# A change to a kernel

A Trainium2 kernel in raw Bass. Each change is traced through the code before it is run; then its result is given, and at the end why.

## The inputs

From the reference program:

~~~python
D_MODEL = 1024
BATCH = 1
SEQ = 256
DEPTH = 2
N_MIXERS = 2
RET_QK_DIM = 256
RET_HEADS = D_MODEL // RET_QK_DIM
RET_V_DIM = 2 * RET_QK_DIM
RET_QK = RET_HEADS * RET_QK_DIM
RET_V = RET_HEADS * RET_V_DIM
RET_CHUNK = 128
ROPE_BASE = 10000.0
DILATED_PAIRS = ((128, 1), (512, 4), (2048, 16))
ATT_GROUPS = 3
ATT_HEAD_DIM = 64
ATT_HEADS = D_MODEL // ATT_HEAD_DIM
ATT_GROUP_W = ATT_HEADS * ATT_HEAD_DIM
BAND_BLOCK = 128
NUM_BUCKETS = 32
MAX_DISTANCE = 2048
D_FF = ((8 * D_MODEL + 3 * 256 - 1) // (3 * 256)) * 256
DEEPNORM_ALPHA = (2 * DEPTH) ** 0.25
DEEPNORM_BETA = (8 * DEPTH) ** -0.25
LN_EPS = 1e-5
GN_EPS = 1e-5
GRID_W = 64
CTX_LEN = 256
N_EVEN = (DEPTH + 1) // 2
N_ODD = DEPTH // 2
C_HYENA = D_MODEL // 2
C_NA = D_MODEL - C_HYENA
NA_HEAD_DIM = 32
NA_HEADS = C_NA // NA_HEAD_DIM
NA_WIN_R = 8
NA_WIN_C = 16
NA_QB = 16
NA_BAND = NA_QB + NA_WIN_C
HYENA_ORDER = 2
HYENA_SHORT = 3
HYENA_EMB = 33
HYENA_BANDS = (HYENA_EMB - 1) // 2
HYENA_FILTER_HID = 64
def setup_inputs(seed=0):
    out = dict(first_inputs(seed))
    for name, value in second_inputs(seed + 1).items():
        if name != "x":
            out[name + "_2"] = value
    return out
def setup_inputs(seed=0):
    import zlib
    import numpy as np
    out = dict(_drawn_inputs(seed))
    spreads = {}
    factors = {'rel_bias': 2.976,
     'hy_f_b1_2': 2.698,
     'hy_f_b2_2': 2.713,
     'hy_f_freq_2': 8.0,
     'na_rpb_2': 2.863,
     'b_router_2': 2.837,
     'final_g_2': 8.535,
     'hy_short_b_2': 2.808}
    for name, (base, spread) in spreads.items():
        noise = np.random.default_rng([zlib.crc32(name.encode()), seed]).standard_normal(out[name].shape)
        drawn = base * np.exp(spread * noise) if base else spread * noise
        out[name] = __import__('jax').numpy.asarray(drawn.astype(out[name].dtype))
    for name, factor in factors.items():
        out[name] = (out[name] * factor).astype(out[name].dtype)
    return out
~~~

## The kernel

This version passes the check below. Parts that the changes do not touch are left out, as marked.

~~~python
from contextlib import ExitStack
import numpy as np
import concourse.bass as bass
from concourse import mybir
F32 = mybir.dt.float32
ALU = mybir.AluOpType
ACT = mybir.ActivationFunctionType
AX_X = mybir.AxisListType.X
P = 128
T = 256
TT = T // P
D = 1024
KD = D // P
# ... lines 14 to 18 left out
ITEMS = 12
SLOT = 2048
BANK = 512
NEG = -1.0e30
RH, RDK, RDV = 4, 256, 512
AG, AH, AHD = 3, 16, 64
BUCKETS, MAX_DIST = 32, 2048
ROWS_W = 384
DILATIONS = ((128, 1), (512, 4), (2048, 16))
HC = 512
NH, NHD = 16, 32
# ... lines 30 to 63 left out
class At:
    def __init__(self, i=None, e=None):
        self.i, self.e = i, e
    def plus(self, value, per_i, per_e=0):
        if self.i is not None:
            value = value + self.i * per_i
        if self.e is not None:
            value = value + self.e * per_e
        return value
HERE = At()
class Signal:
    def __init__(self, sem, stages, credits=0):
        self.sem = sem
        self.base = {}
        total = credits
        for name, count in stages:
            self.base[name] = total
# ... lines 81 to 86 stand in the diff
        def sb(name, shape, dt=F32):
            return ctx.enter_context(nc.sbuf_tensor(name, shape, dt))
        def sem(name):
            return ctx.enter_context(nc.semaphore(name))
        FR = mybir.dt.float32r
        raw3 = sb("raw3", [P, RING, SLOT])
        w_hi = sb("w_hi", [P, SPLIT, HALF], FR)
        w_lo = sb("w_lo", [P, SPLIT, HALF], FR)
        x_hi = sb("x_hi", [P, KD, T], FR)
        x_lo = sb("x_lo", [P, KD, T], FR)
        h_hi = sb("h_hi", [P, KD, T], FR)
        h_lo = sb("h_lo", [P, KD, T], FR)
        x_tok = sb("x_tok", [P, TT, D])
        work = sb("work", [P, TT, D])
        hid = sb("hid", [P, 2304])
# ... lines 102 to 113 left out
        router_lo = sb("router_lo", [P, KD, EXPERTS], FR)
        route = sb("route", [P, TT, 4, EXPERTS])
        over = sb("over", [P, 4, EXPERTS])
        item_pos = sb("item_pos", [P, TT, ITEMS])
        item_gate = sb("item_gate", [P, TT, ITEMS])
        table_f = sb("table_f", [P, ITEMS])
        table = sb("table", [P, ITEMS], mybir.dt.int32)
        pairs = sb("pairs", [P, 2, EXPERTS, EXPERTS])
# ... lines 122 to 127 stand in the diff
        def carve(at, *shape):
            n = int(np.prod(shape))
            assert at + n <= BIG
            v = big[:, at:at + n]
            if len(shape) == 1:
                return v
            names = "abcd"[:len(shape)]
            kw = {k: s for k, s in zip(names[1:], shape[1:])}
            return v.rearrange(f"p ({' '.join(names)}) -> p {' '.join(names)}", **kw)
# ... lines 137 to 145 left out
        r_tmp = carve(19200, 2, T)
        r_y = carve(0, TT, RH * RDV)
        ada_raw = carve(8192, ADA_SLOTS, SLOT)
# ... lines 149 to 160 stand in the diff
        b_rows = carve(1024, ROWS_W)
        y_k = carve(0, 2, 2, 2, HC)
        y_dft = carve(4096, 4, 2, T)
# ... lines 164 to 206 left out
        split_free = sem("split_free")
# ... lines 208 to 212 left out
        bias_in = [sem(f"bias_in{i}") for i in range(2)]
# ... lines 214 to 233 left out
        PROJ = [("ret_in", 24), ("att_in", 36), ("w_in", 16), ("four_a", 8), ("four_y", 4)]
        proj_saved = Signal(sem("proj_saved"), PROJ, credits=6)
# ... lines 236 to 238 left out
        silu_done = Signal(sem("silu_done"), GLU, credits=1)
        h_ready = Signal(sem("h_ready"), GLU)
        h_turned = Signal(sem("h_turned"), GLU)
        h_high = Signal(sem("h_high"), GLU)
        h_cut = Signal(sem("h_cut"), GLU, credits=1)
# ... lines 244 to 260 left out
        HEADS = [("att", 2 * AH), ("nat", 2 * NH)]
        scored = Signal(sem("scored"), HEADS)
        negmax = Signal(sem("negmax"), HEADS)
        probs = Signal(sem("probs"), HEADS)
        probs_t = Signal(sem("probs_t"), HEADS)
# ... lines 266 to 271 stand in the diff
        router_cut = sem("router_cut")
        selg_ready = sem("selg_ready")
        conv_f, conv_y, conv_t, conv_out = sem("conv_f"), sem("conv_y"), sem("conv_t"), sem("conv_out")
# ... lines 275 to 278 left out
        def used(stage, n):
            return SPLIT + 2 * (FIRST_BLOCK[stage] + n) + 2
        block = ctx.enter_context(nc.Block())
        @block.sync
        def _(sp):
            def load(stage, n, src, at=HERE):
                b = FIRST_BLOCK[stage] + n
                if b < RING:
                    pass
                elif b < FIRST_BLOCK["moe"]:
                    sp.wait_ge(split_ready, at.plus(2 * (b - RING) + 2, 12))
                elif n < RING_E and at.e is None:
                    sp.wait_ge(split_ready, 2 * (b - n))
                    if n == 0:
                        sp.wait_ge(x_ready.sem, x_ready.after("m2", 1))
                else:
                    sp.wait_ge(split_ready, at.plus(2 * (b - RING_E) + 2, 12, 84))
                k = src.shape[1]
                sp.dma_start(raw(SLOT_OF[b]).rearrange("p (k w) -> p k w", k=k), src
                             ).then_inc(landed[SLOT_OF[b]], 16)
            def wide(w, c0, half):
                return w.rearrange("(k p) n -> p k n", p=P)[:, 4 * half:4 * half + 4, bass.ds(c0, 512)]
            def narrow(w, c0):
                return w.rearrange("(k p) n -> p k n", p=P)[:, :, bass.ds(c0, 256)]
# ... lines 303 to 329 left out
            for b in range(12):
                if b >= ADA_SLOTS:
                    sp.wait_ge(ada_used, b - ADA_SLOTS + 1)
# ... lines 333 to 337 left out
            for b in range(16):
                load("ret_in", 8 + b, wide(a["ret_w_in"], 2048 + (b // 2) * 512, b % 2))
            for b in range(8):
                load("ret_out", b, down(a["ret_w_out"], 2 * b))
            def ffn(stage, layer):
                up = a["ffn_w_up"][layer, :, :]
                dn = a["ffn_w_down"][layer, :, :]
                load_glu(stage, 5, (narrow(up, 2560), narrow(up, FFN + 2560), down(dn, 20)),
# ... lines 346 to 357 stand in the diff
            for b in range(10):
                load("w_in", b, narrow(a["w_in_2"], b * 256))
            for b in range(2):
                load("w_in", 10 + b, wide(a["w_in_2"], 2560, b))
            for b in range(4):
                load("mix_out", b, down(a["w_mix_out_2"], 2 * b))
            load_glu("ffn2", 5, (narrow(a["ffn_w1_2"], 2560), narrow(a["ffn_w3_2"], 2560), down(a["ffn_w2_2"], 20)),
                     lambda j, half: wide(a["ffn_w1_2"], j * 512, half),
# ... lines 366 to 377 left out
            sp.wait_ge(table_ready, 1)
# ... lines 379 to 382 left out
            for b in range(AHEAD):
                sp.wait_ge(split_ready, count * 84 + (2 * (FIRST_BLOCK["moe"] + b - RING_E) + 2))
                sp.dma_start(raw(b).rearrange("p (k w) -> p k w", k=4), w1[:, 0:4, 0:512]).then_inc(landed[b], 16)
# ... lines 386 to 390 left out
        def _(pool):
# ... lines 392 to 401 left out
            def link(ins):
                steps[0] += 1
                ins.then_inc(ada_step, 1)
                pool.wait_ge(ada_step, steps[0])
# ... lines 406 to 433 left out
            def load_gate(hl, used_by):
# ... lines 435 to 437 left out
                bias = a["b_ada_2"][hl // 2, (hl % 2) * 3072 + 2048:(hl % 2) * 3072 + 3072]
                pool.dma_start(ln_gb[:, 1, :], bias.partition_broadcast(P)).then_inc(ln_in, 16)
# ... lines 440 to 450 left out
            pool.dma_start(b_mask[0:AG * AH, :], a["rel_mask"]).then_inc(aux["bias_consts"], 16)
            pool.wait_ge(ada_ready, 1)
            modulation(1)
            pool.wait_ge(rows_saved, 1)
            pool.dma_start(rows_dram, b_rows[0:AG * AH, :]).then_inc(aux["rows_out"], 16)
            load_ln(2)
# ... lines 457 to 463 stand in the diff
            load_ln(3)
            save_gate(0)
            save_gate(1)
            pool.wait_ge(fm_saved.sem, fm_saved.after("att", 3))
# ... lines 468 to 481 left out
            for h in range(NH):
                if h >= 2:
                    pool.wait_ge(scored.sem, scored.after("nat", 2 * (h - 2) + 1))
                for r in range(2):
                    at = h * 15 * 31 + (WIN_R - 4 + r) * 31 + WIN_C - GRID_W
                    pool.dma_start(n_bias[64 * r:64 * r + 64, h % 2, :].rearrange("p (r c) -> p r c", c=GRID_W),
                                   bass.AP(a["na_rpb_2"].tensor, at, [[1, GRID_W], [31, 6], [1, GRID_W]])
                                   ).then_inc(bias_in[h % 2], 16)
                if h == 0:
                    pool.wait_ge(aux["n_mask"], 16)
                pool.wait_ge(bias_in[h % 2], 16 * (AH // 2) + 32 * (h // 2 + 1))
# ... lines 493 to 504 left out
        def _(pe):
            mm = nc.tensor.matmul
# ... lines 507 to 510 left out
            def cut_block(stage, n, at=HERE):
                return [[v.rearrange("p (k w) -> p k w", k=4) for v in half_block(stage, n, h, at)] for h in range(2)]
            def mm3(dst, lhs, rhs, start, stop):
                mm(dst, lhs[0], rhs[0], start=start, stop=False)
                mm(dst, lhs[0], rhs[1], start=False, stop=False)
                return mm(dst, lhs[1], rhs[0], start=False, stop=stop)
            def x_tile(k, t):
                return x_hi[:, k, t * P:(t + 1) * P], x_lo[:, k, t * P:(t + 1) * P]
            def x_all(k):
                return x_hi[:, k, :], x_lo[:, k, :]
            def column_tile(w, k, cols):
                return w[k // 4][0][:, k % 4, cols], w[k // 4][1][:, k % 4, cols]
# ... lines 523 to 532 left out
            def project_wide(stage, n, g, tiles, free=True, at=HERE):
                base = PROJ_BASE[stage]
                for t in range(len(tiles)):
                    pe.wait_ge(proj_saved.sem, at.plus(base + g + t + 1, 6))
                for q in range(4):
                    hi, lo = (v.rearrange("p (k w) -> p k w", k=2) for v in half_block(stage, n + q // 2, q % 2, at))
                    for t, tile in enumerate(tiles):
                        for k in range(2):
                            kk = 2 * q + k
                            last = mm3(ps[:, 2 + (base + g + t) % 6, :], tile(kk), (hi[:, k, :], lo[:, k, :]),
                                       kk == 0, kk == KD - 1)
                    last.then_inc(split_free, 1)
            def accumulate(stage, n, lhs, k0, start, stop, at=HERE, tiles=TT):
                for k in range(2):
                    hi, lo = half_block(stage, n, k, at)
# ... lines 548 to 555 left out
            def glu(stage, units, odd, tiles, lhs, at=HERE, per_item=0, after_second=None,
# ... lines 557 to 559 left out
                def columns(n, q0, bank, at):
                    for q in (q0, q0 + 1):
                        hi, lo = (v.rearrange("p (k w) -> p k w", k=2) for v in half_block(stage, n, q % 2, at))
# ... lines 563 to 662 left out
            tok_tiles = [lambda k, t=t: x_tile(k, t) for t in range(TT)]
# ... lines 664 to 666 left out
            for h in range(RH):
# ... lines 668 to 677 left out
                for t in range(TT):
                    bank = 1 + (2 * h + t) % 4
# ... lines 680 to 691 left out
            for part in range(2):
                transposes(f"ret{part}", r_y[:, :, part * D:(part + 1) * D], KD, first_bank=4)
                pe.wait_ge(fm_saved.sem, fm_saved.after(f"ret{part}", 3))
                for b in range(4 * part, 4 * part + 4):
                    accumulate("ret_out", b, x_tile, 2 * (b % 4), b == 0, b == 7)
            def first_block_ffn(xa, stage):
# ... lines 698 to 700 left out
                glu(stage, 5, True, TT, x_tile)
# ... lines 702 to 705 left out
            mm(ps[0:AG * AH, 7, 0:ROWS_W], b_tab[0:BUCKETS, 0:AG * AH], b_hot[0:BUCKETS, :],
               start=True, stop=True).then_inc(rows_ready, 1)
            transposes("x2", x_tok, KD)
# ... lines 709 to 728 stand in the diff
                    if h:
                        pe.wait_ge(probs.sem, probs.after(stage, u - 2))
                    scores(h, it).then_inc(scored.sem, 1)
                score(0, 0)
                score(0, 1)
                for h in range(nh):
                    for it in range(2):
                        u = 2 * h + it
                        pe.wait_ge(probs.sem, probs.after(stage, u))
                        if h:
                            pe.wait_ge(probs_fm.sem, probs_fm.after(stage, u - 2))
                        for q in range(n_tr[it]):
                            last = nc.tensor.transpose(psf[:, pt_bank[it] * BANK + q * P:pt_bank[it] * BANK + (q + 1) * P],
                                                       probs_of(it)[:, q * P:(q + 1) * P], ident)
                        last.then_inc(probs_t.sem, 1)
                        if h + 1 < nh:
                            score(h + 1, it)
                    for it in range(2):
                        u = 2 * h + it
                        pe.wait_ge(probs_fm.sem, probs_fm.after(stage, u))
                        if h:
# ... lines 750 to 777 stand in the diff
            for b in range(4):
                accumulate("att_out", b, x_tile, 2 * b, b == 0, b == 3)
            first_block_ffn("x3", "ffn1")
# ... lines 781 to 784 left out
            mm(ps[0:HID, 0, 0:T], y_w12[0:EMB, 0, :], y_feat[0:EMB, :], start=True, stop=True).then_inc(hy_pe, 1)
            pe.wait_ge(hy_act, 1)
            mm(ps[0:HID, 1, 0:T], y_w12[0:HID, 1, :], y_arg[0:HID, 2, :], start=True, stop=True).then_inc(hy_pe, 1)
# ... lines 788 to 800 left out
            for o in range(2):
                pe.wait_ge(hy_dve, 13 + o)
                for part in range(2):
                    for f in range(2):
                        bank = 4 * (o % 2) + 2 * part + f
# ... lines 806 to 818 left out
            g0 = PROJ_BASE["w_in"]
            g = g0
            for b in range(10):
# ... lines 822 to 826 left out
                for f in range(2):
                    wf = [column_tile(w, k, slice(f * P, (f + 1) * P)) for k in range(KD)]
                    dst = ps[:, 2 + (g + f) % 6, 0:T] if wide_k else ps[:, 2 + g % 6, f * T:(f + 1) * T]
# ... lines 830 to 946 left out
            def scatter(nth):
                pe.wait_ge(yc_ready, nth + 1)
                for t in range(TT):
                    for half in range(2):
                        bank = (2, 3, 5, 7)[2 * t + half]
# ... lines 952 to 973 left out
        def _(act):
            steps = [0]
            def link(ins):
                steps[0] += 1
                ins.then_inc(act_step, 1)
                act.wait_ge(act_step, steps[0])
            def ahead(stage, n, at=HERE):
                b = FIRST_BLOCK[stage] + n + AHEAD
                act.wait_ge(landed[SLOT_OF[b]],
                            at.plus(LANDING[b], 32 if b < FIRST_BLOCK["moe"] else 16, 112))
                for h in range(2):
                    m = 2 * (b) + h
# ... lines 986 to 995 stand in the diff
                    act.wait_ge(modulated.sem, modulated.after(stage, q))
                    nc.scalar.activation(hi[:, 2 * q:2 * q + 2, :], mod_tmp[:, 2 * q:2 * q + 2, :], ACT.Copy
                                         ).then_inc(fm_hi.sem, 1)
# ... lines 999 to 1009 left out
            def glu(stage, units, odd, tiles, at=HERE, per_item=0, before_last=None):
                def high(u, at, width=4):
                    act.wait_ge(h_turned.sem, at.plus(h_turned.after(stage, u), 1, per_item))
                    src = psf[:, 6 * BANK:6 * BANK + width * tiles * P].rearrange("p (f t) -> p f t", f=width)
                    nc.scalar.activation(h_hi[:, 0:width, 0:tiles * P], src, ACT.Copy).then_inc(h_high.sem, 1)
                def silu(u, n, at, width=512):
                    act.wait_ge(split_free, at.plus(used(stage, n), 12, 84))
# ... lines 1017 to 1049 left out
            g0 = PROJ_BASE["ret_in"]
            for b in range(8):
                ahead("ret_in", b)
                act.wait_ge(split_free, used("ret_in", b))
                nc.scalar.activation(r_raw[:, b, :, :].rearrange("p f t -> p (f t)"), ps[:, 2 + (g0 + b) % 6, :],
                                     ACT.Copy).then_inc(proj_saved.sem, 1)
            for nb in range(8):
                ahead("ret_in", 8 + 2 * nb)
                ahead("ret_in", 9 + 2 * nb)
                act.wait_ge(split_free, used("ret_in", 8 + 2 * nb + 1))
                for t in range(TT):
                    dst = (r_v if nb < 4 else r_gate)[:, t, (nb % 4) * BANK:(nb % 4 + 1) * BANK]
                    nc.scalar.activation(dst, ps[:, 2 + (g0 + 8 + 2 * nb + t) % 6, :],
                                         ACT.Copy if nb < 4 else ACT.Silu).then_inc(proj_saved.sem, 1)
# ... lines 1064 to 1070 left out
            save_fm("ret1", 4, first_bank=4)
# ... lines 1072 to 1074 left out
            ahead("ret_out", 7)
            save_fm("x1", 4)
            glu("ffn0", 5, True, TT)
# ... lines 1078 to 1103 stand in the diff
                        u = 2 * h + it
                        act.wait_ge(negmax.sem, negmax.after(stage, u))
                        if h:
                            act.wait_ge(probs_t.sem, probs_t.after(stage, u - 2))
# ... lines 1108 to 1116 stand in the diff
            ahead("att_out", 3)
            save_fm("x3", 4)
            glu("ffn1", 5, True, TT)
# ... lines 1120 to 1141 left out
            for b in range(10):
                ahead("w_in", b)
                act.wait_ge(split_free, used("w_in", b))
                if b < 8:
                    dst = z_raw[:, 2 * b:2 * b + 2, :] if b < 6 else n_q[:, 2 * (b - 6):2 * (b - 6) + 2, :]
                    nc.scalar.activation(dst.rearrange("p f t -> p (f t)"), ps[:, 2 + g % 6, :], ACT.Copy,
                                         scale=1.0 if b < 6 else NHD ** -0.5).then_inc(proj_saved.sem, 1)
# ... lines 1149 to 1201 left out
            with act.Fori(0, count) as e:
                at = At(None, e)
                def next_high():
                    act.wait_ge(split_free, at.plus(used("moe", 37), 0, 84))
                    item_high(e + 2)
                glu("moe", 7, False, 1, at, per_item=7, before_last=next_high)
                act.wait_ge(split_free, at.plus(used("moe", 41), 0, 84))
# ... lines 1209 to 1211 left out
                nc.scalar.activation(m_selt, ps[:, 7, 0:T], ACT.Copy).then_inc(yc_ready, 1)
            rms("fin", x_tok, x_of("moe", 0))
        @block.vector
        def _(dve):
            V = nc.vector
            steps = [0]
            def link(ins):
                steps[0] += 1
                ins.then_inc(dve_step, 1)
                dve.wait_ge(dve_step, steps[0])
            V.memset(stat[:, 5:6], 0.0).then_inc(split_free, SPLIT)
# ... lines 1223 to 1225 left out
            V.memset(stat[:, 2:3], 0.0).then_inc(proj_saved.sem, 6)
            V.memset(stat[:, 4:5], 0.0).then_inc(acc_read.sem, 4)
            def ahead(stage, n, at=HERE):
                b = FIRST_BLOCK[stage] + n + AHEAD
                for h in range(2):
                    m = 2 * (b) + h
# ... lines 1232 to 1243 stand in the diff
                for t in range(TT):
                    for half in range(2):
                        c = slice(half * 512, half * 512 + 512)
                        V.scalar_tensor_tensor(work[:, t, c], x_tok[:, t, c], ALPHA, ps[:, 2 * t + half, :],
# ... lines 1248 to 1264 left out
            def rms_scale(stage, src, dst):
# ... lines 1266 to 1269 left out
                for t in range(TT):
                    dve.wait_ge(roots.sem, roots.after(stage, t))
                    link(V.reciprocal(stat[:, 22 + t:23 + t], stat[:, 20 + t:21 + t]))
                    ins = V.tensor_scalar(dst[:, t, :], src[:, t, :], stat[:, 22 + t:23 + t], None, ALU.mult)
                    if stage == "fin":
                        link(ins)
                        ins = V.tensor_tensor(dst[:, t, :], dst[:, t, :], ln_gb[:, 0, :], ALU.mult)
                    ins.then_inc(x_ready.sem, 1)
            def modulate(stage, src, hl, which, hi, lo):
# ... lines 1279 to 1282 left out
                dst = f_x if hi is None else mod_tmp
                for q in range(4):
                    dve.wait_ge(transposed.sem, transposed.after(stage, q))
                    for c in (2 * q, 2 * q + 1):
                        ins = V.tensor_scalar(dst[:, c, :], ps[:, q, (c % 2) * T:(c % 2 + 1) * T],
# ... lines 1288 to 1311 left out
            def glu(stage, units, odd, tiles, at=HERE, per_item=0, after_first=None, after_second=None,
                    before_last=None):
                def low(u, at, width=4):
                    dve.wait_ge(h_high.sem, at.plus(h_high.after(stage, u), 1, per_item))
                    src = psf[:, 6 * BANK:6 * BANK + width * tiles * P].rearrange("p (f t) -> p f t", f=width)
# ... lines 1317 to 1357 left out
            def save_modulation(hl):
                dve.wait_ge(ada_turned, hl + 1)
                n = 1 if hl else 2
                src = ps[:, 4 if hl else 6, 0:48].rearrange("p (f c) -> p f c", c=2)
# ... lines 1362 to 1391 left out
            def group_norm(u):
                h, t = u // 2, u % 2
                bank = 1 + u % 4
# ... lines 1395 to 1423 left out
            save_fm("x1", 4)
            glu("ffn0", 5, True, TT)
            layer_norm("ffn0", "x2", 1, used("ffn0", 32))
            save_modulation(1)
            ahead("ffn0", 32)
            dve.wait_ge(rows_ready, 1)
# ... lines 1430 to 1438 stand in the diff
                    if h:
                        dve.wait_ge(probs.sem, probs.after(stage, 2 * (h - 1) + it))
                    link(V.reduce_max(stat[:, 44 + it:45 + it], scores_of(it), AX_X))
                    V.tensor_scalar(stat[:, 40 + it:41 + it], stat[:, 44 + it:45 + it], -1.0, None, ALU.mult
                                    ).then_inc(negmax.sem, 1)
                row_max(0, 0)
                row_max(0, 1)
                for h in range(nh):
                    for it in range(2):
                        u = 2 * h + it
                        dve.wait_ge(probs_t.sem, probs_t.after(stage, u))
                        if h:
                            dve.wait_ge(mixed.sem, mixed.after(stage, u - 2))
                        V.tensor_copy(pt_of(it), pt_psum(it)).then_inc(probs_fm.sem, 1)
                        if h + 1 < nh:
                            row_max(h + 1, it)
                    for it in range(2):
                        u = 2 * h + it
                        link(V.reciprocal(stat[:, 46 + it:47 + it], stat[:, 42 + it:43 + it]))
# ... lines 1458 to 1468 stand in the diff
            ahead("att_out", 3)
            save_fm("x3", 4)
            glu("ffn1", 5, True, TT)
            layer_norm("ffn1", "x4", 3, used("ffn1", 32))
# ... lines 1473 to 1492 left out
            for o in range(2):
                dve.wait_ge(hy_pe, 11 + o)
                link(V.tensor_scalar(y_rn[:, o, :], ps[:, 2 + o, :], RMS_EPS, None, ALU.add))
                V.reciprocal(y_rn[:, o, :], y_rn[:, o, :]).then_inc(hy_dve, 1)
# ... lines 1497 to 1501 left out
            for o in range(2):
                dve.wait_ge(hy_pe, 13 + o)
                for part in range(2):
                    for f in range(2):
                        ins = V.tensor_tensor(y_k[:, o, part, f, :], ps[:, 4 * (o % 2) + 2 * part + f, :],
# ... lines 1507 to 1709 left out
PROJ_BASE = {"ret_in": 0, "att_in": 24, "w_in": 60, "four_a": 76, "four_y": 84}
# ... lines 1711 to 1728 left out
    rows = [np.where((dist >= 0) & (dist % dil == 0) & (dist <= win), 0.0, NEG) for win, dil in DILATIONS]
# ... lines 1730 to 1790 left out
    ins = {n: nc.dram_tensor(f"in_{n}", v.shape, _mybir.dt.float32, kind="ExternalInput").ap()
           for n, v in arrays.items()}
# ... lines 1793 to 1796 left out
~~~

## The check

Each version is built for the chip and then run in the instruction-level simulator with its race detector on. The run must end, and the outputs must be finite and agree with the reference within bounds. A version can fail by a data race, a semaphore race, a deadlock, NaN or inf, wrong values, a read of memory that it has not written, or a refusal by the build. The simulator fills memory that was never written with NaN and refuses most reads of bytes that still belong to an earlier tile.

## Change 1, to the kernel above

~~~diff
--- before.py
+++ after.py
@@ -81,6 +81,11 @@
             total += count
     def after(self, stage, k=0):
         return self.base[stage] + k + 1
+def att_blocks(h):
+    if h >= 12:
+        return ()
+    first = 9 * (h // 4 + 1) + (0, 3, 5, 7)[h % 4]
+    return tuple(range(first, first + (3, 2, 2, 2)[h % 4]))
 def build(nc, a, out):
     ctx = ExitStack()
     with ctx:
@@ -122,6 +127,9 @@
         gates = sb("gates", [P, TT, EXPERTS])
         BIG = 20032
         big = sb("big", [P, BIG])
+        big_at = nc.sbuf_base - 4 * BIG
+        def over_big(name, at, *shape):
+            return nc.alloc_sbuf_tensor_at(name, [P, *shape], FR, offset=big_at + 4 * at)
         ps = ctx.enter_context(nc.psum_tensor("ps", [P, 8, BANK], F32))
         ident, rev, ones, tri, iota = (sq[:, i, :] for i in range(5))
         psf = ps[:, :, :].rearrange("p b n -> p (b n)")
@@ -149,12 +157,22 @@
         ada_rows = carve(0, 3 * D)
         def ada_acc(hl, bank):
             return carve((0 if hl == 2 else 4096) + bank * BANK, BANK)
-        a_q = carve(0, 24, T)
-        a_k = carve(6144, 24, T)
-        a_v = carve(12288, TT, AG * D)
+        a_q_hi = over_big("a_q_hi", 0, 2, 2 * AG, T)
+        a_q_lo = over_big("a_q_lo", 3072, 2, 2 * AG, T)
+        a_k_hi = over_big("a_k_hi", 6144, 2, 2 * AG, T)
+        a_k_lo = over_big("a_k_lo", 9216, 2, 2 * AG, T)
+        a_v = over_big("a_v", 12288, 2, 2, TT, AG * T)
         a_p = hid[:, 0:1152]
-        a_pt = hid[:, 1152:2304]
+        a_pt_hi = h_hi[:, :, :].rearrange("p k t -> p (k t)")
+        a_pt_lo = h_lo[:, :, :].rearrange("p k t -> p (k t)")
+        a_stat = sb("a_stat", [P, 6, AH])
         a_bias = carve(18432, 2, AG, T)
+        def as_rows(v):
+            return v.rearrange("p k (t i) -> p (k t) i", i=P)
+        def reversed_rows(v):
+            return v.rearrange("p k (t i) -> p (k t) i", i=P)[:, :, ::-1]
+        def turned(v, quad, g):
+            return reversed_rows(v[:, quad % 2, 2 * g:2 * g + 2, :])
         b_hot = carve(0, 384)
         b_tab = carve(384, 48)
         b_mask = carve(512, ROWS_W)
@@ -266,6 +284,9 @@
         probs_fm = Signal(sem("probs_fm"), HEADS)
         mixed = Signal(sem("mixed"), HEADS)
         head_saved = Signal(sem("head_saved"), HEADS)
+        probs_hi = Signal(sem("probs_hi"), HEADS)
+        qkv_hi = sem("qkv_hi")
+        att_scaled = sem("att_scaled")
         masked = sem("masked")
         hy_pe, hy_dve, hy_act = sem("hy_pe"), sem("hy_dve"), sem("hy_act")
         tok_saved = sem("tok_saved")
@@ -346,12 +367,9 @@
                          lambda j, half: wide(up, j * 512, half), lambda j, half: wide(up, j * 512 + FFN, half),
                          lambda k: down(dn, k * 2))
             ffn("ffn0", 0)
-            with sp.Fori(0, 4) as i:
-                for b in range(6):
-                    load("att_in", b, narrow(a["attn_w_in"], i * 1536 + b * 256), At(i))
-            with sp.Fori(0, 2) as i:
-                for b in range(6):
-                    load("att_in", 24 + b, wide(a["attn_w_in"], i * 1536 + (6144 + (b // 2) * 512), b % 2), At(i))
+            for n in range(36):
+                quad, part, g = n // 9, n % 9 // 3, n % 3
+                load("att_in", n, narrow(a["attn_w_in"], part * AG * D + g * D + quad * T))
             for b in range(4):
                 load("att_out", b, down(a["attn_w_out"], 2 * b))
             ffn("ffn1", 1)
@@ -457,7 +475,7 @@
             pool.wait_ge(aux["rows_out"], 16)
             for h in range(AH):
                 if h >= 2:
-                    pool.wait_ge(scored.sem, scored.after("att", 2 * (h - 2) + 1))
+                    pool.wait_ge(negmax.sem, negmax.after("att", 2 * (h - 2) + 1))
                 pool.dma_start(a_bias[:, h % 2, :, :],
                                bass.AP(rows_dram.tensor, h * ROWS_W, [[1, P], [AH * ROWS_W, AG], [1, T]])
                                ).then_inc(bias_in[h % 2], 16)
@@ -709,20 +727,20 @@
             pe.wait_ge(fm_saved.sem, fm_saved.after("x2", 3))
             pe.wait_ge(rows_saved, 1)
             pe.wait_ge(ada_saved, 8)
-            g0 = PROJ_BASE["att_in"]
-            with pe.Fori(0, 4) as i:
-                for b in range(6):
-                    w = cut_block("att_in", b, At(i))
-                    pe.wait_ge(proj_saved.sem, g0 + b + 1 + i * 6)
-                    for f in range(2):
-                        for k in range(KD):
-                            last = mm3(ps[:, 2 + (g0 + b) % 6, f * T:(f + 1) * T],
-                                       column_tile(w, k, slice(f * P, (f + 1) * P)), x_all(k), k == 0, k == KD - 1)
-                    last.then_inc(split_free, 2)
-            with pe.Fori(0, 2) as i:
-                for b in range(3):
-                    project_wide("att_in", 24 + 2 * b, 24 + 2 * b, tok_tiles, at=At(i))
-            pe.wait_ge(proj_saved.sem, proj_saved.after("att_in", 35))
+            def att_block(n):
+                part, bank = n % 9 // 3, 6 + n % 2
+                w = cut_block("att_in", n)
+                if n >= 2:
+                    pe.wait_ge(proj_saved.sem, proj_saved.after("att_in", n - 2))
+                for f in range(2):
+                    for k in range(KD):
+                        if part < 2:
+                            last = mm3(ps[:, bank, f * T:(f + 1) * T], column_tile(w, k, slice(f * P, (f + 1) * P)),
+                                       x_all(k), k == 0, k == KD - 1)
+                        else:
+                            last = mm3(ps[:, bank, f * T:(f + 1) * T], x_tile(k, f), column_tile(w, k, slice(0, T)),
+                                       k == 0, k == KD - 1)
+                last.then_inc(split_free, 2)
             def heads(stage, nh, scores, n_tr, pt_bank, probs_of, pt_of, mix):
                 def score(h, it):
                     u = 2 * h + it
@@ -750,28 +768,65 @@
                             pe.wait_ge(head_saved.sem, head_saved.after(stage, u - 2))
                         mix(h, it, pt_of(it)).then_inc(mixed.sem, 1)
             def att_scores(h, it):
-                if it == 0:
-                    pe.wait_ge(bias_in[h % 2], 16 * (h // 2 + 1))
+                quad, f, r = h // 4, h % 4 // 2, h % 2 * AHD
                 n = (it + 1) * P
-                at = it * BANK
+                pe.wait_ge(proj_saved.sem, proj_saved.after("att_in", 9 * quad + 5))
+                if h:
+                    pe.wait_ge(negmax.sem, negmax.after("att", 2 * (h - 1) + it))
                 for g in range(AG):
-                    f, r = g * 8 + h // 2, (h % 2) * AHD
-                    o = psf[:, at + g * n:at + (g + 1) * n]
-                    mm(o, a_q[r:r + AHD, f, it * P:(it + 1) * P], a_k[r:r + AHD, f, 0:n], start=True, stop=False)
-                    last = mm(o, rev, a_bias[:, h % 2, g, T - n:T], start=False, stop=True)
-                return last
-            def att_mix(h, it, pt):
-                n = it + 1
-                for g in range(AG):
-                    for j in range(n):
-                        q = g * n + j
-                        last = mm(ps[:, 6 + it, 0:AHD], pt[:, q * P:(q + 1) * P],
-                                  a_v[:, j, g * D + h * AHD:g * D + (h + 1) * AHD],
-                                  start=q == 0, stop=q == AG * n - 1)
-                return last
-            heads("att", AH, att_scores, (3, 6), (3, 4), lambda it: a_p[:, 384 * it:384 + 768 * it],
-                  lambda it: a_pt[:, 384 * it:384 + 768 * it], att_mix)
-            pe.wait_ge(head_saved.sem, head_saved.after("att", 2 * AH - 1))
+                    at = it * BANK + g * n
+                    q = [v[r:r + AHD, quad % 2, 2 * g + f, it * P:(it + 1) * P] for v in (a_q_hi, a_q_lo)]
+                    k = [v[r:r + AHD, quad % 2, 2 * g + f, 0:n] for v in (a_k_hi, a_k_lo)]
+                    last = mm3(psf[:, at:at + n], q, k, True, True)
+                last.then_inc(scored.sem, 1)
+            def att_turn(h, it):
+                u = 2 * h + it
+                pe.wait_ge(probs.sem, probs.after("att", u))
+                if h:
+                    pe.wait_ge(probs_fm.sem, probs_fm.after("att", u - 2))
+                for q in range(AG * (it + 1)):
+                    o = (3 + it) * BANK + q * P
+                    last = nc.tensor.transpose(psf[:, o:o + P], a_p[:, 384 * it + q * P:384 * it + (q + 1) * P], ident)
+                last.then_inc(probs_t.sem, 1)
+            def att_mix(h, it):
+                u, quad, n = 2 * h + it, h // 4, it + 1
+                if h % 4 == 0:
+                    pe.wait_ge(proj_saved.sem, proj_saved.after("att_in", 9 * quad + 8))
+                pe.wait_ge(probs_fm.sem, probs_fm.after("att", u))
+                if h:
+                    pe.wait_ge(head_saved.sem, head_saved.after("att", u - 2))
+                at = 384 if it == 0 else 2 * BANK + T
+                both = psf[:, at:at + 2 * AHD].rearrange("p (a c) -> p a c", a=2)
+                for q in range(AG * n):
+                    g, j = q // n, q % n
+                    c = g * T + h % 4 * AHD
+                    o = 384 * it + q * P
+                    mm(both, a_pt_hi[:, o:o + P], a_v[:, quad % 2, :, j, c:c + AHD], start=q == 0, stop=False)
+                for q in range(AG * n):
+                    g, j = q // n, q % n
+                    c = g * T + h % 4 * AHD
+                    o = 384 * it + q * P
+                    last = mm(psf[:, at:at + AHD], a_pt_lo[:, o:o + P], a_v[:, quad % 2, 0, j, c:c + AHD],
+                              start=False, stop=q == AG * n - 1)
+                last.then_inc(mixed.sem, 1)
+            for n in range(9):
+                att_block(n)
+            att_scores(0, 0)
+            att_scores(0, 1)
+            for h in range(AH):
+                att_turn(h, 0)
+                att_turn(h, 1)
+                blocks = att_blocks(h)
+                for n in blocks[:1]:
+                    att_block(n)
+                if h + 1 < AH:
+                    att_scores(h + 1, 0)
+                    att_scores(h + 1, 1)
+                att_mix(h, 0)
+                att_mix(h, 1)
+                for n in blocks[1:]:
+                    att_block(n)
+            pe.wait_ge(att_scaled, TT)
             transposes("att", work, KD)
             pe.wait_ge(fm_saved.sem, fm_saved.after("att", 3))
             wait_acc("att_out")
@@ -986,10 +1041,11 @@
                     act.wait_ge(split_free, at.plus(m + 1, 12, 84))
                     nc.scalar.activation(w_hi[:, m % SPLIT, :], raw(SLOT_OF[b])[:, h * HALF:(h + 1) * HALF], ACT.Copy
                                          ).then_inc(hi_ready, 1)
-            def save_fm(stage, n, first_bank=0, k0=0, hi=x_hi):
+            def save_fm(stage, n, first_bank=0, k0=0, hi=x_hi, rows=as_rows):
                 for q in range(n):
                     act.wait_ge(transposed.sem, transposed.after(stage, q))
-                    nc.scalar.activation(hi[:, k0 + 2 * q:k0 + 2 * q + 2, :], ps[:, first_bank + q % 4, :], ACT.Copy
+                    nc.scalar.activation(rows(hi[:, k0 + 2 * q:k0 + 2 * q + 2, :]),
+                                         ps[:, first_bank + q % 4, :].rearrange("p (a i) -> p a i", i=P), ACT.Copy
                                          ).then_inc(fm_hi.sem, 1)
             def save_modulated(stage, hi=x_hi):
                 for q in range(4):
@@ -1078,26 +1134,53 @@
             root("ln1")
             ahead("ffn0", 32)
             save_fm("x2", 4)
-            g0 = PROJ_BASE["att_in"]
             act.wait_ge(aux["rows_out"], 16)
-            for part in range(2):
-                with act.Fori(0, 2) as i:
-                    for b in range(6):
-                        ahead("att_in", 12 * part + b, At(i))
-                        act.wait_ge(split_free, used("att_in", 12 * part + b) + i * 12)
-                        dst = (a_k if part else a_q).rearrange("p f t -> p (f t)")
-                        nc.scalar.activation(dst[:, bass.ds(i * 3072 + b * BANK, BANK)], ps[:, 2 + (g0 + b) % 6, :],
-                                             ACT.Copy, scale=1.0 if part else AHD ** -0.5).then_inc(proj_saved.sem, 1)
-            v_flat = a_v.rearrange("p t n -> p (t n)")
-            with act.Fori(0, 2) as i:
-                for b in range(3):
-                    ahead("att_in", 24 + 2 * b, At(i))
-                    ahead("att_in", 25 + 2 * b, At(i))
-                    act.wait_ge(split_free, used("att_in", 24 + 2 * b + 1) + i * 12)
-                    for t in range(TT):
-                        nc.scalar.activation(v_flat[:, bass.ds(i * 1536 + t * AG * D + b * BANK, BANK)],
-                                             ps[:, 2 + (g0 + 24 + 2 * b + t) % 6, :], ACT.Copy
-                                             ).then_inc(proj_saved.sem, 1)
+            def att_high(n):
+                quad, part, g = n // 9, n % 9 // 3, n % 3
+                ahead("att_in", n)
+                act.wait_ge(split_free, used("att_in", n))
+                if quad >= 2:
+                    act.wait_ge(mixed.sem, mixed.after("att", 8 * (quad - 1) - 1))
+                src = ps[:, 6 + n % 2, :]
+                if part == 0:
+                    ins = nc.scalar.activation(turned(a_q_hi, quad, g), src.rearrange("p (a i) -> p a i", i=P), ACT.Copy,
+                                               scale=AHD ** -0.5)
+                elif part == 1:
+                    ins = nc.scalar.activation(a_k_hi[:, quad % 2, 2 * g:2 * g + 2, :],
+                                               src.rearrange("p (f t) -> p f t", f=2), ACT.Copy)
+                else:
+                    ins = nc.scalar.activation(a_v[:, quad % 2, 0, :, g * T:(g + 1) * T],
+                                               src.rearrange("p (t c) -> p t c", t=TT), ACT.Copy)
+                ins.then_inc(qkv_hi, 1)
+            def att_exp(h, it):
+                u = 2 * h + it
+                act.wait_ge(negmax.sem, negmax.after("att", u))
+                p = a_p[:, 384 * it:384 + 768 * it]
+                nc.scalar.activation(p, p, ACT.Exp, bias=a_stat[:, it, h:h + 1], scale=-1.0,
+                                     accum_out=a_stat[:, 2 + it, h:h + 1]).then_inc(probs.sem, 1)
+            def att_probs(h, it):
+                u = 2 * h + it
+                act.wait_ge(probs_t.sem, probs_t.after("att", u))
+                if h:
+                    act.wait_ge(mixed.sem, mixed.after("att", u - 2))
+                o, n = (3 + it) * BANK, 384 * (it + 1)
+                nc.scalar.activation(a_pt_hi[:, 384 * it:384 * it + n], psf[:, o:o + n], ACT.Copy
+                                     ).then_inc(probs_hi.sem, 1)
+            for n in range(9):
+                att_high(n)
+            att_exp(0, 0)
+            att_exp(0, 1)
+            for h in range(AH):
+                att_probs(h, 0)
+                att_probs(h, 1)
+                blocks = att_blocks(h)
+                for n in blocks[:1]:
+                    att_high(n)
+                if h + 1 < AH:
+                    att_exp(h + 1, 0)
+                    att_exp(h + 1, 1)
+                for n in blocks[1:]:
+                    att_high(n)
             def heads(stage, nh, scores_of, probs_of):
                 for h in range(nh):
                     for it in range(2):
@@ -1108,9 +1191,7 @@
                             act.wait_ge(head_saved.sem, head_saved.after(stage, u - 2))
                         nc.scalar.activation(probs_of(it), scores_of(it), ACT.Exp, bias=stat[:, 40 + it:41 + it],
                                              accum_out=stat[:, 42 + it:43 + it]).then_inc(probs.sem, 1)
-            heads("att", AH, lambda it: psf[:, BANK * it:BANK * it + 384 * (it + 1)],
-                  lambda it: a_p[:, 384 * it:384 + 768 * it])
-            save_fm("att", 4)
+            save_fm("att", 4, rows=reversed_rows)
             for b in range(3):
                 ahead("att_out", b)
             root("ln2")
@@ -1232,12 +1313,12 @@
                     dve.wait_ge(hi_ready, at.plus(m + 1, 12, 84))
                     V.tensor_tensor(w_lo[:, m % SPLIT, :], raw(SLOT_OF[b])[:, h * HALF:(h + 1) * HALF],
                                     w_hi[:, m % SPLIT, :].bitcast(F32), ALU.subtract).then_inc(split_ready, 1)
-            def save_fm(stage, n, first_bank=0, k0=0):
+            def save_fm(stage, n, first_bank=0, k0=0, rows=as_rows):
                 for q in range(n):
                     dve.wait_ge(fm_hi.sem, fm_hi.after(stage, q))
-                    V.tensor_tensor(x_lo[:, k0 + 2 * q:k0 + 2 * q + 2, :],
-                                    ps[:, first_bank + q % 4, :].rearrange("p (k t) -> p k t", k=2),
-                                    x_hi[:, k0 + 2 * q:k0 + 2 * q + 2, :].bitcast(F32), ALU.subtract
+                    V.tensor_tensor(rows(x_lo[:, k0 + 2 * q:k0 + 2 * q + 2, :]),
+                                    ps[:, first_bank + q % 4, :].rearrange("p (a i) -> p a i", i=P),
+                                    rows(x_hi[:, k0 + 2 * q:k0 + 2 * q + 2, :]).bitcast(F32), ALU.subtract
                                     ).then_inc(fm_saved.sem, 1)
             def layer_norm(stage, xs, n, acc):
                 dve.wait_ge(split_free, acc)
@@ -1430,9 +1511,73 @@
             V.tensor_tensor(b_rows[0:AG * AH, :], ps[0:AG * AH, 7, 0:ROWS_W], b_mask[0:AG * AH, :], ALU.add
                             ).then_inc(rows_saved, 1)
             save_fm("x2", 4)
-            with dve.Fori(0, 6) as i:
-                for b in range(6):
-                    ahead("att_in", b, At(i))
+            def att_low(n):
+                quad, part, g = n // 9, n % 9 // 3, n % 3
+                ahead("att_in", n)
+                dve.wait_ge(qkv_hi, n + 1)
+                src = ps[:, 6 + n % 2, :]
+                if part == 0:
+                    ins = V.scalar_tensor_tensor(turned(a_q_lo, quad, g), src.rearrange("p (a i) -> p a i", i=P),
+                                                 AHD ** -0.5, turned(a_q_hi, quad, g).bitcast(F32),
+                                                 ALU.mult, ALU.subtract)
+                elif part == 1:
+                    c = slice(2 * g, 2 * g + 2)
+                    ins = V.tensor_tensor(a_k_lo[:, quad % 2, c, :], src.rearrange("p (f t) -> p f t", f=2),
+                                          a_k_hi[:, quad % 2, c, :].bitcast(F32), ALU.subtract)
+                else:
+                    c = slice(g * T, (g + 1) * T)
+                    ins = V.tensor_tensor(a_v[:, quad % 2, 1, :, c], src.rearrange("p (t c) -> p t c", t=TT),
+                                          a_v[:, quad % 2, 0, :, c].bitcast(F32), ALU.subtract)
+                ins.then_inc(proj_saved.sem, 1)
+            def att_max(h, it):
+                u, n = 2 * h + it, (it + 1) * P
+                dve.wait_ge(scored.sem, scored.after("att", u))
+                if it == 0:
+                    dve.wait_ge(bias_in[h % 2], 16 * (h // 2 + 1))
+                if h:
+                    dve.wait_ge(probs_t.sem, probs_t.after("att", u - 2))
+                V.tensor_tensor_reduce(a_p[:, 384 * it:384 + 768 * it].rearrange("p (g n) -> p g n", g=AG),
+                                       psf[:, it * BANK:it * BANK + AG * n].rearrange("p (g n) -> p g n", g=AG),
+                                       a_bias[:, h % 2, :, T - n:T], -1.0, 3.0e38, ALU.add, ALU.min,
+                                       a_stat[:, it, h:h + 1]).then_inc(negmax.sem, 1)
+            def att_probs(h, it):
+                u = 2 * h + it
+                dve.wait_ge(probs_hi.sem, probs_hi.after("att", u))
+                o, n = (3 + it) * BANK, 384 * (it + 1)
+                c = slice(384 * it, 384 * it + n)
+                V.tensor_tensor(a_pt_lo[:, c], psf[:, o:o + n], a_pt_hi[:, c].bitcast(F32), ALU.subtract
+                                ).then_inc(probs_fm.sem, 1)
+            def att_save(h, it):
+                u = 2 * h + it
+                dve.wait_ge(mixed.sem, mixed.after("att", u))
+                at = 384 if it == 0 else 2 * BANK + T
+                V.reduce_sum(work[:, it, h * AHD:(h + 1) * AHD],
+                             psf[:, at:at + 2 * AHD].rearrange("p (a c) -> p c a", a=2), AX_X
+                             ).then_inc(head_saved.sem, 1)
+            for n in range(9):
+                att_low(n)
+            att_max(0, 0)
+            att_max(0, 1)
+            for h in range(AH):
+                att_probs(h, 0)
+                att_probs(h, 1)
+                blocks = att_blocks(h)
+                for n in blocks[:1]:
+                    att_low(n)
+                if h + 1 < AH:
+                    att_max(h + 1, 0)
+                    att_max(h + 1, 1)
+                att_save(h, 0)
+                att_save(h, 1)
+                for n in blocks[1:]:
+                    att_low(n)
+            dve.wait_ge(probs.sem, probs.after("att", 2 * AH - 1))
+            dve.wait_ge(head_saved.sem, head_saved.after("att", 2 * AH - 1))
+            link(V.reciprocal(a_stat[:, 4:6, :], a_stat[:, 2:4, :]))
+            for t in range(TT):
+                w = work[:, t, :].rearrange("p (h c) -> p h c", h=AH)
+                V.tensor_tensor(w, w, a_stat[:, 4 + t, :].unsqueeze(2).broadcast_to([P, AH, AHD]), ALU.mult
+                                ).then_inc(att_scaled, 1)
             def heads(stage, nh, hd, scores_of, pt_psum, pt_of, out_bank, dst):
                 def row_max(h, it):
                     dve.wait_ge(scored.sem, scored.after(stage, 2 * h + it))
@@ -1458,11 +1603,7 @@
                         dve.wait_ge(mixed.sem, mixed.after(stage, u))
                         V.tensor_scalar(dst(h, it), ps[:, out_bank + it, 0:hd], stat[:, 46 + it:47 + it], None,
                                         ALU.mult).then_inc(head_saved.sem, 1)
-            heads("att", AH, AHD, lambda it: psf[:, BANK * it:BANK * it + 384 * (it + 1)],
-                  lambda it: psf[:, (3 + it) * BANK:(3 + it) * BANK + 384 * (it + 1)],
-                  lambda it: a_pt[:, 384 * it:384 + 768 * it], 6,
-                  lambda h, it: work[:, it, h * AHD:(h + 1) * AHD])
-            save_fm("att", 4)
+            save_fm("att", 4, rows=reversed_rows)
             for b in range(3):
                 ahead("att_out", b)
             layer_norm("att_out", "x3", 2, used("att_out", 3))
~~~

### Trace

1. Hunks in order.
   - `att_blocks(h)` schedules projection blocks 9..35.
   - `over_big` lays FR tensors over `big`. `a_q_*`, `a_k_*`, `a_v` are double-buffered by quad. `a_pt_*` move to `h_hi`/`h_lo`, and `a_stat` is new.
   - New semaphores are `probs_hi`, `qkv_hi`, `att_scaled`.
   - Loads follow quad order. Pool bias reuse waits on `negmax`.
   - PE: `att_block` in banks 6/7, `att_scores` in banks 0 to 2, `att_turn` in 3 to 5, `att_mix` in spare columns of banks 0 and 2.
   - ACT: `att_high`, `att_exp`, `att_probs`, reversed `save_fm`.
   - DVE: `att_low`, `att_max`, `att_probs`, `att_save`, final scaling.

2. Overlay extents. Each q/k tensor is 2*6*256 = 3072 words, at 0, 3072, 6144, 9216. `a_v` is 2*2*2*768 = 6144 words, from 12288 to 18432. `a_bias` takes 18432..19968 of 20032. `a_pt_*` needs 1152 of 2048 words. Nothing overlaps. `b_rows` at 1024 lies under `a_q_hi`, but ACT first runs `act.wait_ge(aux["rows_out"], 16)`. `a_stat` adds 384 bytes.

3. Block order. h=0 gives 9,10,11; h=1 gives 12,13; h=2 gives 14,15; h=3 gives 16,17; h=4 starts at 18; h=11 ends at 34,35. Scores of head 4 are issued in iteration 3 and need block 9+5=14, which iteration 2 finished. Its mix needs block 17, issued at the end of iteration 3. All three engines use the same order. Load columns are `part*3072 + g*1024 + quad*256`, four heads of 64, matching `h % 4 * AHD`. Each block still adds 2 to `split_free`, 72 in total as before (4*12 + 2*12).

4. Does quad 2 overwrite quad 0 too early? `att_high(18)` waits `mixed.after("att", 7)`, the mix of head 3, tile 1. PE issues that in iteration 3, after every quad 0 score. Block 27 waits index 15, head 7. The DVE lows follow `qkv_hi`. The overwrite is ordered and makes no cycle.

5. Banks 6 and 7 for projection: block n waits `proj_saved.after("att_in", n - 2)`, incremented by DVE only after ACT's read (`qkv_hi`). Blocks 0 and 1 follow `rows_saved`, `ada_saved` and the x2 `fm_saved` wait. The count reaches 6+24+36 = 66 as before, and the w_in increments come later. Closed.

6. Values. `q` is stored with rows reversed per 128, so PSUM row i pairs with `a_bias` row i without the `rev` matmul. `V.tensor_tensor_reduce` writes -(s+b) and its minimum is -max. Exp with `scale=-1.0` and that bias gives exp(s+b-max). The masked value becomes +1e30, below the seed 3e38. The output rows are reversed and `save_fm("att", 4, rows=reversed_rows)` turns them back on both engines. The mix forms hi*hi and hi*lo in two halves, adds lo*hi into the first, and `reduce_sum` joins them. The algebra holds.

7. SBUF hazards. `att_max(h)` overwrites `a_p` after `probs_t` of u-2, the last reader. ACT writes `a_pt_hi` after `mixed` u-2, and DVE's low part follows `probs_hi`. Pool refills `a_bias` after `negmax` of head h-2, its new reader. The final reciprocal waits for all `probs`, and PE waits `att_scaled` 2 before transposing. `att_max` takes one PSUM input and one SBUF input, as VectorE allows. These all close.

8. PSUM written bits. Scores tile 0 is psf 0..384 and mix tile 0 is 384..512, both bank 0. Tile 1 scores are 512..1280, banks 1 and 2; its mix is 1280..1408, bank 2. A start clears the bits of the whole bank. PE finishes all of `att_scores(h+1, it)` before `att_mix(h, it)` starts, so no group is open when another starts in its bank. Data already written survives the clearing. No wrong sum follows.

9. Can another engine touch bank 0 while PE writes it? Take h=0. PE issues `att_scores(1,0)`, incrementing `scored` to 3, then `att_scores(1,1)`, then `att_mix(0,0)`. The mix waits only for `proj_saved`, `probs_fm.after("att", 0)` and, for h>0, `head_saved` u-2. DVE's order is `att_probs(0,0)`, `att_probs(0,1)`, `att_low(9)`, `att_max(1,0)`, `att_max(1,1)`, `att_save(0,0)`. `probs_fm` for u=0 fires before `att_max(1,0)` begins. No wait in `att_mix(0,0)` covers `negmax` of u=2. PE may write bank 0 columns 384..511 while DVE reads bank 0 columns 0..383, on all four quadrants.

10. Does another wait close it? `att_scores(1,0)` and `(1,1)` wait for `negmax` u=0 and u=1 only. The turns wait for `probs` u=0,1. The first wait for `negmax` u=2 is in `att_scores(2,0)`, after both mixes. Nothing closes it. The Trainium skill's PSUM page makes a TensorE write against a VectorE read in one bank and quadrant a collision even at disjoint columns, and asks for guarding by bank.

11. Middle trip, tile 1, h=5. `att_max(6,1)` reads 512..1280, so bank 2 as well, once `scored` for u=13 fires. PE goes on with `att_mix(5,0)`, six short matmuls, then `att_mix(5,1)`, twelve more into bank 2. It needs only `probs_fm` u=11 and `head_saved` u=9. The 768-element read is long against the short mix, so overlap is likely in time as well as unordered.

12. The reverse direction: `att_save(h,0)` reads bank 0 after `mixed`. `att_scores(h+2,0)` waits `negmax` of head h+1, which DVE issued before that save. PE's turns of h+1 need `probs` and an older `probs_fm`, neither covering `head_saved` of h. This pair is unordered too. On the last trip, h=15, there are no next scores and the final waits close it.

13. Forecast. Bytes, counts and values hold. The fault is the sharing of banks 0 and 2 between scores and mixes, first met at `att_mix(0,0)` beside `att_max(1,0)`. The expected result is a PSUM bank conflict; the remaining doubt is whether the detector reports disjoint columns of one bank.

Verdict before the run: it fails with a data race (chance of passing: 33 in 100).

### Result

The version failed with a data race.

~~~text
PsumBankConflict: PSUM bank conflict (core 0): DVE READ(ps) and the earlier PE WRITE(ps) both use PSUM bank 0, partitions 0-31, and nothing orders them: the earlier instruction is PE instruction #2580 and engine DVE is only synchronized with PE instructions through #2565.
Prior Instruction I-3907 :  PE Matmult out=[dt.float32@ps_set+384:[[4096, 128], [1, 64]]] in=[dt.float32r@a_v_53_set+512:[[6144, 128], [1, 64]], dt.float32r@h_lo_set+256:[[2048, 128], [1, 128]]] start_tensor_calc=False stop_tensor_calc=True tile_size=(128, 128) tile_position=(0, 0)  update:S[mixed]++1
Current Instruction I-12471 : DVE TENSOR_TENSOR_REDUCE_ADD_MIN wait:S[probs_t]>=1 out=[dt.float32@hid_set:[[2304, 128], [1, 384]], dt.float32@a_stat_set+1:[[96, 128], [1, 1]]] in=[dt.float32@ps_set:[[4096, 128], [1, 384]], dt.float32@big_set+19328:[[20032, 128], [256, 3], [1, 128]], 300000000000000000000000000000000000000, -1] isa_opcode=175 verify=True op_name=TENSOR_TENSOR_REDUCE_ADD_MIN rd1_en=True subdim=0 shape=CustomDveShape.STT imm2=0.0 row=1 perf_max=0 stateful=False 
~~~

## Trying a fix

Step 9 found it. The PE write at `ps_set+384` reading `h_lo_set+256` is the last matmul of `att_mix(0, 0)`. The DVE read with `a_stat_set+1` and `big_set+19328` is `att_max(1, 0)`. Both use bank 0 unordered; step 12 names the reverse pair, mended too.

~~~diff
--- before.py
+++ after.py
@@ -774,4 +774,6 @@
                 if h:
                     pe.wait_ge(negmax.sem, negmax.after("att", 2 * (h - 1) + it))
+                if h >= 2:
+                    pe.wait_ge(head_saved.sem, head_saved.after("att", 2 * (h - 2) + it))
                 for g in range(AG):
                     at = it * BANK + g * n
@@ -797,4 +799,6 @@
                     pe.wait_ge(head_saved.sem, head_saved.after("att", u - 2))
                 at = 384 if it == 0 else 2 * BANK + T
+                if h + 1 < AH:
+                    pe.wait_ge(negmax.sem, negmax.after("att", 2 * (h + 1) + it))
                 both = psf[:, at:at + 2 * AHD].rearrange("p (a c) -> p a c", a=2)
                 for q in range(AG * n):
~~~

Each mix now follows the `att_max` that reads its bank, and each score write follows the `att_save` of two heads before. Those DVE instructions need only PE work issued earlier, so no cycle appears, and both semaphores rise in DVE order. What may still show is a fault hidden so far: the second half of `both` never gets a `stop=True`, and the custom reduction, reversed rows and left-out stages have not run to the end. Chance of passing: 82 in 100.

The patched version passed the check.

The run confirms that both waits together leave no conflict and no deadlock, and that the unstopped second half of `both` is accepted; the patched version was not run on a chip. The patch cures the fault and keeps the spare-column layout. It gives up the overlap of each mix with the next head's `att_max` of the same tile. The `head_saved` hunk was not tested alone. The older `head_saved` wait in `att_mix` is redundant: DVE issues `att_probs(h, it)`, whose `probs_fm` the mix waits for, after that `att_save`.

## Why change 1 failed

The deciding rule, in both the message and the Trainium skill's PSUM page, is bank and quadrant, not columns. In the kernel before the change the mix used `ps[:, 6 + it, 0:AHD]`, a bank apart from the scores, and each later score waited for the `probs` of the head before. A chip would be harmed if the accesses coincide: PSUM_COLLISION and wrong reads, by that page; not run.

The trace in hindsight. The forecast was right. Steps 9 and 10 decided it, and they rest on printed lines alone. Step 12 is false as a general claim: "This pair is unordered too". For h = 0, 4, 8 the first block of the next iteration (12, 21, 30) waits on `proj_saved` for block 10, 19, 28, whose `att_low` DVE issues after `att_save(h, ...)`. For h=12 no projection block is left: `att_scores(14,0)` waits for `negmax` of head 13 and for `proj_saved` of block 32, both incremented by DVE before `att_save(12,0)`, so the pair is open there. The patched version closes it with the `head_saved` wait in `att_scores`, and the pairs of steps 9 and 11 with the `negmax` wait in `att_mix`. The result settles step 13's doubt: disjoint columns of one bank are reported.

To carry over. When a change parks a matmul output in unused columns of a bank, list every other engine's access to any column of that bank in the quadrants that the output covers, and find the wait that orders each one against the new writes.
